# A change to a kernel

A Trainium2 kernel in raw Bass. Each change is traced through the code before it is run; then its result is given, and at the end why.

## The inputs

From the reference program:

~~~python
D_MODEL = 1024
BATCH = 1
SEQ = 1024
DEPTH = 1
DEC_BATCH = 8
DEC_SEQ = 1
PAST_LEN = 8192
PAGE_SIZE = 128
CHUNK = 128
GM_HEADS = 8
GM_DIM = D_MODEL // 2 // GM_HEADS
GM_WIDTH = GM_HEADS * GM_DIM
N_HEADS = 8
KV_HEADS = 2
HEAD_DIM = 64
GROUP = N_HEADS // KV_HEADS
WINDOW = 128
ATT_BLOCK = 128
ROPE_THETA = 10000.0
Q_WIDTH = N_HEADS * HEAD_DIM
KV_WIDTH = KV_HEADS * HEAD_DIM
D_FF = 3 * D_MODEL
CONV_W = 3
EPS = 1e-6
IN_WIDTH = 2 * GM_WIDTH + Q_WIDTH + 2 * KV_WIDTH + 2 * D_MODEL
kernel_name = 'hybrid_gmlp_swa_sink_convffn_step'
_drawn_inputs = setup_inputs
def setup_inputs(seed: int = 0) -> dict:
    key = jax.random.key(seed)
    ks = jax.random.split(key, 24)
    f32 = jnp.float32
    w_buf = min(WINDOW, PAST_LEN)
    nrm = lambda k, shape, s: jax.random.normal(k, shape, f32) * s
    return {
        'x_prompt': nrm(ks[0], (BATCH, SEQ, D_MODEL), 1.0),
        'x_sample': nrm(ks[1], (DEC_BATCH, DEC_SEQ, D_MODEL), 1.0),
        'cache_swa_k': nrm(ks[2], (DEPTH, DEC_BATCH, w_buf, KV_HEADS, HEAD_DIM), 1.0),
        'cache_swa_v': nrm(ks[3], (DEPTH, DEC_BATCH, w_buf, KV_HEADS, HEAD_DIM), 1.0),
        'state_ffn_conv': nrm(ks[4], (DEPTH, DEC_BATCH, CONV_W - 1, 2 * D_FF), 1.0),
        'g_mix': 1.0 + nrm(ks[5], (DEPTH, D_MODEL), 0.05),
        'w_in': nrm(ks[6], (DEPTH, D_MODEL, IN_WIDTH), D_MODEL ** -0.5),
        'ln_v_g': 1.0 + nrm(ks[7], (DEPTH, GM_WIDTH), 0.05),
        'ln_v_b': nrm(ks[8], (DEPTH, GM_WIDTH), 0.02),
        'w_s': nrm(ks[9], (DEPTH, GM_HEADS, CHUNK, CHUNK), CHUNK ** -0.5),
        'b_s': 1.0 + nrm(ks[10], (DEPTH, GM_HEADS, CHUNK), 0.1),
        'sinks': nrm(ks[11], (DEPTH, N_HEADS), 0.5),
        'w_pa': nrm(ks[12], (DEPTH, GM_WIDTH, D_MODEL), GM_WIDTH ** -0.5),
        'w_pb': nrm(ks[13], (DEPTH, Q_WIDTH, D_MODEL), Q_WIDTH ** -0.5),
        'w_o': nrm(ks[14], (DEPTH, D_MODEL, D_MODEL), D_MODEL ** -0.5),
        'g_ffn': 1.0 + nrm(ks[15], (DEPTH, D_MODEL), 0.05),
        'w_up': nrm(ks[16], (DEPTH, D_MODEL, 2 * D_FF), D_MODEL ** -0.5),
        'conv_w': nrm(ks[17], (DEPTH, CONV_W, 2 * D_FF), CONV_W ** -0.5),
        'conv_b': nrm(ks[18], (DEPTH, 2 * D_FF), 0.02),
        'w_down': nrm(ks[19], (DEPTH, D_FF, D_MODEL), D_FF ** -0.5),
        'g_final': 1.0 + nrm(ks[20], (D_MODEL,), 0.05),
    }
def setup_inputs(seed=0):
    import zlib
    import numpy as np
    out = dict(_drawn_inputs(seed))
    spreads = {}
    factors = {'ln_v_b': 2.959, 'sinks': 8.0, 'conv_b': 3.944}
    for name, (base, spread) in spreads.items():
        noise = np.random.default_rng([zlib.crc32(name.encode()), seed]).standard_normal(out[name].shape)
        drawn = base * np.exp(spread * noise) if base else spread * noise
        out[name] = __import__('jax').numpy.asarray(drawn.astype(out[name].dtype))
    for name, factor in factors.items():
        out[name] = (out[name] * factor).astype(out[name].dtype)
    return out
~~~

## The kernel

This version passes the check below. Parts that the changes do not touch are left out, as marked.

~~~python
import math
import numpy as np
import concourse.bass as bass
from concourse import mybir
F32 = mybir.dt.float32
F32R = mybir.dt.float32r
ALU = mybir.AluOpType
ACT = mybir.ActivationFunctionType
AX = mybir.AxisListType
P = 128
D = 1024
SEQ = 1024
NS = 8
T = SEQ + NS
NPC = 3
PC = T // NPC
KT = D // P
GMW = 512
NB = SEQ // P
HEADS, KVH, HD = 8, 2, 64
GRP = HEADS // KVH
SCALE = HD ** -0.5
DFF = 3 * D
EPS = 1e-6
NPAIR = DFF // P
GP = 4
NG = NPAIR // GP
ZW = 2 + SEQ + 3 * NS
CW = ZW - 2
CH = 8 * P
MASKED = -1.0e30
LAST_PC = (0, 416, 800, T)
LW = 416
X0 = 4 * P
C_GMV = 0
C_K, C_Q, C_V, C_U = 4, 5, 9, 10
C_G = 14
C_WO = 46
C_UP0 = 54
C_LOOP = 62
C_LAST = 62 + 12 * (NG - 1)
def build(nc, x_t, w_main, w_half, w_ffn, cols, rope, eye, lnv, ws_t, bs_t, ws_first, mask, sink_rows, sink_cols,
# ... lines 43 to 46 left out
    nc.alloc_sbuf_tensor("arena", [P, arena_bytes // 4], F32)
    row = T * 4
    R_H = base
    R_QY = R_H + 16 * row
    R_KV = R_QY + 8 * row
    R_M = R_KV + 4 * row
    R_YA = R_M + 8 * row
    R_RSTD = R_YA + 8 * row
    R_RAW = R_RSTD + row
    R_HL = R_RAW + 2 * CH * 4
    R_SMALL = R_HL + 4 * CH * 4
    small_at = [R_SMALL]
    def at(name, shape, dt, offset):
        return nc.alloc_sbuf_tensor_at(name, shape, dt, offset=offset)
    def small(name, shape, dt=F32):
        words = 1
        for s in shape[1:]:
            words *= s
        t = at(name, shape, dt, small_at[0])
        small_at[0] += (words * 4 + 31) // 32 * 32
        assert small_at[0] <= base + arena_bytes, small_at[0] - base - arena_bytes
        return t
# ... lines 69 to 81 left out
    Vh = at("Vh", [P, NB, P], F32R, R_KV + 2 * row)
    Vl = at("Vl", [P, NB, P], F32R, R_KV + 2 * row + NB * P * 4)
    ssq = at("ssq", [P, T], F32, R_KV)
    nsq = at("nsq", [P, T], F32, R_KV + row)
    nt = at("nt", [P, T], F32, R_KV + 2 * row)
    bsb = at("bsb", [P, 4, P], F32, R_KV)
    wsh = at("wsh", [P, HEADS, P], F32R, R_KV + row)
    wsl = at("wsl", [P, HEADS, P], F32R, R_KV + row + 4096)
# ... lines 90 to 96 left out
    R_SA = R_M + NB * GMW * 4 + 3072
# ... lines 98 to 104 left out
    MG = at("MG", [P, KT, T], F32, R_M)
# ... lines 106 to 110 left out
    U = at("U", [P, 4, T], F32, R_YA + 4 * row)
# ... lines 112 to 118 left out
    X1 = at("X1", [P, KT, T], F32, R_YA)
    rstd = at("rstd", [P, T], F32, R_RSTD)
# ... lines 121 to 128 left out
    R_Z = R_QY + 8 * row
# ... lines 130 to 132 left out
    R_WD = R_Z + 4 * 4224
# ... lines 134 to 136 left out
    R_PAR = R_WD + 4 * CH * 4
    cpar = at("cpar", [P, 2 * NPAIR, 4], F32, R_PAR)
    cst = at("cst", [P, 2 * NPAIR, NS, 2], F32, R_PAR + 768)
    cnew = at("cnew", [P, 2 * NPAIR, 2 + 2 * NS], F32, R_PAR + 768 + 3072)
    sqe = at("sqe", [P, 2, LW], F32, R_PAR + 768 + 3072 + 3456)
    assert R_PAR + 768 + 3072 + 3456 + 2 * LW * 4 <= R_YA
    R_N2 = R_Z
    nv2 = at("nv2", [P, LW], F32, R_N2)
    nsq2 = at("nsq2", [P, LW], F32, R_N2 + LW * 4)
    nt2 = at("nt2", [P, LW], F32, R_N2 + 2 * LW * 4)
    nsm = at("nsm", [P, T], F32, R_QY)
    ntm = at("ntm", [P, T], F32, R_QY + row)
    colsb = small("colsb", [P, 3, KT])
    ident = small("ident", [P, P])
    ones = small("ones", [P, P])
    vS = small("vS", [NS, P])
    mixS = small("mixS", [P, 4, NS])
    rtok = small("rtok", [P, NB + 1])
    mv = small("mv", [P, NB + 1, 2])
    lnr = small("lnr", [P, 3, NB + 1])
# ... lines 157 to 159 left out
    mx = small("mx", [P, 2, GRP])
    nm = small("nm", [P, 2, GRP])
    sm = small("sm", [P, 2, GRP])
    es = small("es", [P, 2, GRP])
# ... lines 164 to 166 left out
    PS = nc.alloc_psum_tensor("PS", [P, 8, 512], F32)
# ... lines 168 to 170 left out
    def thirds(ap):
        return ap.rearrange("p (c t) -> p c t", c=NPC)
    def pcs(p):
        return slice(p * PC, (p + 1) * PC)
    def blk(b):
        return slice(b * P, (b + 1) * P)
    def sem(name):
        return nc.alloc_semaphore(name)
    raw_full = [sem("raw_full0"), sem("raw_full1")]
    w_hi, w_lo, w_used = sem("w_hi"), sem("w_lo"), sem("w_used")
# ... lines 181 to 183 left out
    cols_in, small_in, rope_in, band_in = sem("cols_in"), sem("small_in"), sem("rope_in"), sem("band_in")
# ... lines 185 to 187 left out
    k_out, v_out, gm_out, s_out, y_out = sem("k_out"), sem("v_out"), sem("gm_out"), sem("s_out"), sem("y_out")
    ones_set, h_hi, h_lo, sq_done, ss_done = sem("ones_set"), sem("h_hi"), sem("h_lo"), sem("sq_done"), sem("ss_done")
    stat_done, v_done, root_done, rstd_done = sem("stat_done"), sem("v_done"), sem("root_done"), sem("rstd_done")
    tok_done, rt_done, rtok_done, gv_done = sem("tok_done"), sem("rt_done"), sem("rtok_done"), sem("gv_done")
    lnv_done, lns_done, ln_done, mixp_done, mix_done = (sem("lnv_done"), sem("lns_done"), sem("ln_done"),
                                                        sem("mixp_done"), sem("mix_done"))
    ln_sub, ln_mul = sem("ln_sub"), sem("ln_mul")
# ... lines 195 to 210 left out
    f_ev, z_rdy, c0_done, conv_done, cnew_done, gelu_done, g_done, g_hi, g_lo, dn_half = (
        sem("f_ev"), sem("z_rdy"), sem("c0_done"), sem("conv_done"), sem("cnew_done"), sem("gelu_done"),
        sem("g_done"), sem("g_hi"), sem("g_lo"), sem("dn_half"))
    last_mm, y_ev, sum_done, yg_done, y_done, y_done_p = (sem("last_mm"), sem("y_ev"), sem("sum_done"), sem("yg_done"),
                                                          sem("y_done"), sem("y_done_p"))
    dve_step, pool_step = sem("dve_step"), sem("pool_step")
    class Link:
        def __init__(self, eng, s):
            self.eng, self.s, self.n, self.off = eng, s, 0, 0
        def __call__(self, ins):
            self.n += 1
            ins.then_inc(self.s, 1)
            self.eng.wait_ge(self.s, self.off + self.n)
    def mm3(out, ah, al, bh, bl, first, last):
        nc.tensor.matmul(out, ah, bh, start=first, stop=False)
        nc.tensor.matmul(out, ah, bl, start=False, stop=False)
        return nc.tensor.matmul(out, al, bh, start=False, stop=last)
    F = lambda ap: ap.bitcast(F32)
    def load(sp, half, j, src, n=CH, wait=True):
        if wait:
            sp.wait_ge(w_lo, 2 * half + j - 1)
        sp.dma_start(raw[:, j, 0:n], src).then_inc(raw_full[j], 16)
    def split_hi(act, half, j, dst=None, n=CH, used=None):
        act.wait_ge(raw_full[j], 16 * half + 16)
        if used is None:
            used = 2 * half + j - 1
        if used is not False:
            act.wait_ge(w_used, used)
        nc.scalar.activation(Wh[:, j, 0:n] if dst is None else dst, raw[:, j, 0:n], ACT.Copy).then_inc(w_hi, 1)
    def split_lo(pool, half, j, dst=None, n=CH):
        h, l = (Wh[:, j, 0:n], Wl[:, j, 0:n]) if dst is None else dst
        pool.wait_ge(w_hi, 2 * half + j + 1)
        nc.gpsimd.tensor_tensor(l, raw[:, j, 0:n], F(h), ALU.subtract).then_inc(w_lo, 1)
    def gmv_dst(c):
        return (Wgh[:, 2 * c:2 * c + 2, :].rearrange("p k n -> p (k n)"),
                Wgl[:, 2 * c:2 * c + 2, :].rearrange("p k n -> p (k n)"))
    UNITS = 2 * NB
    QUARTERS = [4, 4] + [3] * 16
    FILL = [[4 + sum(QUARTERS[:i]) + n for n in range(QUARTERS[i])] for i in range(UNITS + 2)]
    U_END = [[i for i in range(UNITS + 2) if 4 * NPC * (t + 1) - 1 in FILL[i]][0] for t in range(4)]
    VN_ORDER = [0, 4, 5, 6, 7, 1, 2, 3]
    def filled(i):
        return [n // 4 for n in FILL[i] if n % 4 == 3 and n < 48]
    def halves(u):
        return u + 1 if u < 2 else 2 * u
    LAST_ORDER = [list(range(KT)), list(range(KT)), [1, 2, 3, 4, 5, 6, 7, 0]]
    LAST_ROOT = {(1, 3): 0, (2, 3): 1, (2, 7): 2}
    YP = 3
    def lcs(p):
        return slice(LAST_PC[p], LAST_PC[p + 1])
    def lw(p):
        return LAST_PC[p + 1] - LAST_PC[p]
    block_cm = nc.Block()
    block = block_cm.__enter__()
    @block.sync
    def _(sp):
        def x_load(k):
            sp.dma_start(x_raw[:, k, :], x_t[:, k, :]).then_inc(x_in[k], 16)
# ... lines 269 to 276 left out
        for c in (2, 3, 4, 5):
            load(sp, c // 2, c % 2, w_main[c])
        sp.wait_ge(w_used, 4)
        sp.dma_start(rope_sb[:, :, :], rope).then_inc(rope_in, 16)
        load(sp, 3, 0, w_main[6])
# ... lines 282 to 358 left out
    def _(act):
        A = nc.scalar.activation
# ... lines 361 to 367 left out
        act.wait_ge(x0_in, 16)
        A(Hh[:, 0, 0:X0], x_raw[:, 0, 0:X0], ACT.Copy, scale=colsb[:, 0, 0:1]).then_inc(h0_hi, 1)
        for k in range(KT):
            act.wait_ge(x_in[k], 16)
            c0 = X0 if k == 0 else 0
            A(Hh[:, k, c0:T], x_raw[:, k, c0:T], ACT.Copy, scale=colsb[:, 0, k:k + 1]).then_inc(h_hi, 1)
            if k == 0:
                act.wait_ge(raw_full[0], 16)
                A(Wgh[:, 1, :], raw[:, 0, GMW:CH], ACT.Copy).then_inc(w_hi, 1)
            elif k in (1, 3, 5):
                c = {1: 1, 3: 2, 5: 3}[k]
                split_hi(act, c // 2, c % 2, gmv_dst(c)[0], used=False)
            if k >= 3:
                act.wait_ge(ss_done, k - 2)
            A(ssq[:, :] if k == 0 else sqx[:, k % 2, :], x_raw[:, k, :], ACT.Square).then_inc(sq_done, 1)
        for c in (4, 5):
            split_hi(act, c // 2, c % 2, used=False)
        act.wait_ge(v_done, NPC)
        A(nsq[:, :], ssq[:, :], ACT.Sqrt).then_inc(root_done, 1)
        for t in range(NB + 1):
            n, bank = P if t < NB else NS, t % 7
            if t == 0:
                act.wait_ge(rtok_done, 2)
            if t < NB:
                act.wait_ge(tok_done, t + 1)
            else:
                act.wait_ge(w_used, 4)
            A(gv[0:n, t, :], PS[0:n, bank, :], ACT.Gelu_apprx_tanh, scale=rtok[0:n, t:t + 1]).then_inc(gv_done, 1)
        act.wait_ge(lnv_done, 1)
        A(lnr[:, 1, :], lnr[:, 0, :], ACT.Sqrt).then_inc(lns_done, 1)
        for n in range(6):
            split_hi(act, 3 + n // 2, n % 2)
# ... lines 400 to 414 left out
        def vn_round(b):
            A(vnh[:, b, :], vnf[:, b, :], ACT.Copy).then_inc(vn_hi, 1)
# ... lines 417 to 481 left out
        def ffn_in_hi(act, k):
            if k < 6:
                act.wait_ge(wo_done, 2 * KT + k + 2)
            else:
                act.wait_ge(w_used, C_UP0)
            A(Hh[:, k, :], X1[:, k, :], ACT.Copy, scale=colsb[:, 1, k:k + 1]).then_inc(h_hi, 1)
        def gate(q):
            act.wait_ge(g_ev, q + 1)
            A(sig[:, :], sig[:, :], ACT.Tanh, scale=0.5).then_inc(th_done, 1)
# ... lines 491 to 494 left out
        def merged_hi(p, k0, k1):
            A(MSh[p % 2][:, k0:k1, :], MG[:, k0:k1, pcs(p)], ACT.Copy, scale=0.5).then_inc(mg_hi, 1)
# ... lines 497 to 504 left out
        for w in range(NPC * KT):
# ... lines 506 to 515 left out
            act.wait_ge(x1_ev, w + 1)
            A(rstd[:, pcs(p)] if m == 0 else MG[:, m, pcs(p)], X1[:, m, pcs(p)], ACT.Square).then_inc(sq_done, 1)
            if w >= 18:
                ffn_in_hi(act, w - 18)
        for k in (6, 7):
            ffn_in_hi(act, k)
        act.wait_ge(v_done, 2 * NPC)
        A(nsm[:, :], rstd[:, :], ACT.Sqrt).then_inc(root_done, 1)
        act.wait_ge(par_in, 32)
        def after_a(pair):
            act.wait_ge(z_rdy, 2 * pair + 1)
            act.wait_ge(g_done, pair)
            A(ca[:, :], zb[0][:, 2:ZW], ACT.Identity, scale=cpar[:, bass.ds(2 * pair, 1), 2],
              bias=cpar[:, bass.ds(2 * pair, 1), 3]).then_inc(c0_done, 1)
        def after_b(pair, gated=True):
            act.wait_ge(conv_done, 2 * pair + 1)
            A(ca[:, :], ca[:, :], ACT.Gelu_apprx_tanh).then_inc(gelu_done, 1)
            act.wait_ge(z_rdy, 2 * pair + 2)
            act.wait_ge(g_lo, pair)
            A(cb[:, :], zb[1][:, 2:ZW], ACT.Identity, scale=cpar[:, bass.ds(2 * pair + 1, 1), 2],
              bias=cpar[:, bass.ds(2 * pair + 1, 1), 3]).then_inc(c0_done, 1)
            if gated:
                gate_hi(pair, None)
        def gate_hi(pair, slot):
            slot = gate_slot[0] if slot is None else slot
            act.wait_ge(g_done, pair + 1)
            A(Gh[:, slot, 0:SEQ], cb[:, 0:SEQ], ACT.Copy)
            A(Gh[:, slot, SEQ:T], cb[:, SEQ + 2:CW:3], ACT.Copy).then_inc(g_hi, 1)
# ... lines 544 to 564 left out
        for w in range(NPC * KT):
            p, i = w // KT, w % KT
            m = LAST_ORDER[p][i]
            X = X1[:, m, lcs(p)]
            act.wait_ge(y_ev, w + 1)
            if i >= 1 and w >= 3:
                act.wait_ge(sum_done, 7 * p + max(i - 2, 0))
            A(rstd[:, lcs(p)] if i == 0 else sqe[:, i % 2, 0:lw(p)], X, ACT.Square).then_inc(sq_done, 1)
            act.wait_ge(sq_done, KT + NPC * KT + w + 1)
            A(X, X, ACT.Copy, scale=colsb[:, 2, m:m + 1]).then_inc(yg_done, 1)
            if (p, i) in LAST_ROOT:
                q = LAST_ROOT[p, i]
                act.wait_ge(v_done, 2 * NPC + q + 1)
                A(nsq2[:, 0:lw(q)], nv2[:, 0:lw(q)], ACT.Sqrt).then_inc(root_done, 1)
    @block.gpsimd
    def _(pool):
        TT = nc.gpsimd.tensor_tensor
        def add_squares(p, i, own, sq, buf):
            pool.wait_ge(sq_done, sq)
            if i > 1:
                pool.wait_ge(ss_done, own)
            TT(rstd[:, pcs(p)], rstd[:, pcs(p)], buf, ALU.add).then_inc(ss_done, 1)
        for k in range(KT):
            if k == 0:
# ... lines 589 to 595 left out
            if k:
                pool.wait_ge(sq_done, k + 1)
                if k > 1:
                    pool.wait_ge(ss_done, k - 1)
                TT(ssq[:, :], ssq[:, :], sqx[:, k % 2, :], ALU.add).then_inc(ss_done, 1)
        for c in (4, 5):
            split_lo(pool, c // 2, c % 2)
        pool.wait_ge(gv_done, NB + 1)
        nc.gpsimd.memset(Qz[:, :, :], 0.0).then_inc(qz_zero, 1)
        pool.wait_ge(small_in, 96)
        for t in range(NB + 1):
            n = P if t < NB else NS
            pool.wait_ge(ln_sub, t + 1)
# ... lines 609 to 648 left out
        def keep_conv(tile, z, count):
            zs = z[:, SEQ + 2:ZW].rearrange("p (b c) -> p b c", c=3)
            pool.wait_ge(z_rdy, count)
            nc.gpsimd.tensor_copy(cnew[:, bass.ds(tile, 1), 0:2], z[:, SEQ:SEQ + 2].rearrange("p (a c) -> p a c", a=1))
            nc.gpsimd.tensor_copy(cnew[:, bass.ds(tile, 1), 2:2 + 2 * NS].rearrange("p a (b c) -> p (a b) c", c=2),
                                  zs[:, :, 1:3]).then_inc(cnew_done, 1)
        def gate_lo(pair, slot):
            pool.wait_ge(g_hi, pair + 1)
            TT(Gl[:, slot, 0:SEQ], cb[:, 0:SEQ], F(Gh[:, slot, 0:SEQ]), ALU.subtract)
            TT(Gl[:, slot, SEQ:T], cb[:, SEQ + 2:CW:3], F(Gh[:, slot, SEQ:T]), ALU.subtract).then_inc(g_lo, 1)
# ... lines 659 to 676 left out
                    if j % 2:
                        gate_lo(4 * g + 4 + (j - 4) // 2, (j - 4) // 2)
        for q in range(NPC):
            pool.wait_ge(rstd_done, 3 + q)
            pool.wait_ge(yg_done, KT * (q + 1))
            for m in range(KT - YP if q == 2 else 0, KT):
                TT(X1[:, m, lcs(q)], X1[:, m, lcs(q)], rstd[:, lcs(q)], ALU.mult).then_inc(y_done_p, 1)
    @block.vector
    def _(dve):
        V = nc.vector
        TT, STT, TS = V.tensor_tensor, V.scalar_tensor_tensor, V.tensor_scalar
        link = Link(dve, dve_step)
        def newton(v, s, t, out, step, steps):
            dve.wait_ge(step, steps)
            link(V.reciprocal(s, s))
            link(TT(t, s, s, ALU.mult))
            link(TT(t, t, v, ALU.mult))
            link(TS(t, t, -0.5, 1.5, ALU.mult, ALU.add))
            return TT(out, t, s, ALU.mult)
        def mean(v, bank, n):
            dve.wait_ge(stat_done, n + 1)
            w = v.shape[-1]
            TS(v, PS[:, bank, 0:w], 1.0 / D, EPS, ALU.mult, ALU.add).then_inc(v_done, 1)
        V.memset(ones[:, :], 1.0).then_inc(ones_set, 1)
        link(V.memset(mv[:, :, :], 1.0))
        dve.wait_ge(cols_in, 16)
        dve.wait_ge(x0_in, 16)
        dve.wait_ge(h0_hi, 1)
        STT(Hl[:, 0, 0:X0], x_raw[:, 0, 0:X0], colsb[:, 0, 0:1], F(Hh[:, 0, 0:X0]), ALU.mult, ALU.subtract)\
# ... lines 706 to 709 left out
            dve.wait_ge(h_hi, k + 1)
            STT(Hl[:, k, c0:T], x_raw[:, k, c0:T], colsb[:, 0, k:k + 1], F(Hh[:, k, c0:T]), ALU.mult, ALU.subtract)\
                .then_inc(h_lo, 1)
        for p in range(NPC):
            mean(ssq[:, pcs(p)], 5 + p, p)
        dve.wait_ge(v_done, NPC)
        newton(ssq[:, :], nsq[:, :], nt[:, :], rstd[:, :], root_done, 1).then_inc(rstd_done, 1)
        dve.wait_ge(rt_done, 1)
        V.tensor_copy(rtok[:, 0:NB], PS[:, 7, 0:NB]).then_inc(rtok_done, 1)
        V.tensor_copy(rtok[0:NS, NB:NB + 1], PS[0:NS, 7, NB:NB + 1]).then_inc(rtok_done, 1)
        for t in range(NB + 1):
            n = P if t < NB else NS
            dve.wait_ge(gv_done, t + 1)
            link(V.bn_stats(bst[0:n, t, :], gv[0:n, t, :]))
            link(V.bn_aggr(mv[0:n, t, :], bst[0:n, t, :]))
        TS(lnr[:, 0, :], mv[:, :, 1], EPS, None, ALU.add).then_inc(lnv_done, 1)
        dve.wait_ge(lnv_done, 1)
        link(newton(lnr[:, 0, :], lnr[:, 1, :], lnr[:, 2, :], lnr[:, 2, :], lns_done, 1))
        dve.wait_ge(small_in, 96)
        for t in range(NB + 1):
            n = P if t < NB else NS
# ... lines 731 to 737 left out
        link(TS(snk[:, 0, :], snk[:, 0, :], -1.0, None, ALU.mult))
        link(TS(snS[:, 0:1], snS[:, 0:1], -1.0, None, ALU.mult))
        dve.wait_ge(rope_in, 16)
        def tile_ev(n):
            dve.wait_ge(w_used, 5 + n)
            if n == 2:
                dve.wait_ge(k_out, 16)
            if n >= 2:
                dve.wait_ge(rot_hi, n - 1)
                dve.wait_ge(rot_lo, n - 1)
            TT(thirds(zt[:, n % 2, :]), PS[:, 3 * (n % 2):3 * (n % 2) + 3, 0:PC], rstd3, ALU.mult).then_inc(z_ev, 1)
        def rotated_lo(n):
            dve.wait_ge(rot_done, n + 1)
# ... lines 751 to 788 left out
        def fill_ev(f):
            t, p = f // NPC, f % NPC
            if p < 2:
                dve.wait_ge(u_done, 2 * t + p + 1)
            else:
                dve.wait_ge(w_used, C_U + t + 1)
            TT(U[:, t, pcs(p)], PS[:, f % 2, 0:PC], rstd[:, pcs(p)], ALU.mult).then_inc(u_ev, 1)
        def vn_rest(b):
            dve.wait_ge(vn_hi, VN_ORDER.index(b) + 1)
            TT(vnl[:, b, :], vnf[:, b, :], F(vnh[:, b, :]), ALU.subtract).then_inc(vn_lo, 1)
# ... lines 799 to 875 left out
        def gate_ev(q):
            dve.wait_ge(w_used, C_G + 1 + 2 * q)
            dve.wait_ge(p_ev, q)
            TT(thirds(sig[:, :]), PS[:, 0:3, 0:PC], rstd3, ALU.mult).then_inc(g_ev, 1)
        def branch_a(q):
            dve.wait_ge(th_done, q + 1)
            dve.wait_ge(w_used, C_G + 2 + 2 * q)
            STT(MGv[:, bass.ds(3 * q, 3), :], thirds(sig[:, :]), 1.0, PS[:, 3:6, 0:PC], ALU.add, ALU.mult)\
                .then_inc(p_ev, 1)
        def branch_b(q, m):
            dve.wait_ge(th_done, q + 1)
            dve.wait_ge(w_used, C_G + 2 + 2 * q)
            link(STT(thirds(sig[:, :]), thirds(sig[:, :]), 1.0, PS[:, 3:6, 0:PC], ALU.add, ALU.mult))
            TT(MGv[:, bass.ds(3 * m, 3), :], MGv[:, bass.ds(3 * m, 3), :], thirds(sig[:, :]), ALU.add)\
                .then_inc(p_ev, 1)
# ... lines 891 to 902 left out
        link.off = 0
        link.n = n0 + KT - 1
        def merged_lo(p, k0, k1, n):
            dve.wait_ge(mg_hi, n)
            STT(MSl[p % 2][:, k0:k1, :], MG[:, k0:k1, pcs(p)], 0.5, F(MSh[p % 2][:, k0:k1, :]),
                ALU.mult, ALU.subtract).then_inc(mg_lo, 1)
        def ffn_in_lo(k):
            dve.wait_ge(h_hi, KT + k + 1)
            STT(Hl[:, k, :], X1[:, k, :], colsb[:, 1, k:k + 1], F(Hh[:, k, :]), ALU.mult, ALU.subtract)\
                .then_inc(h_lo, 1)
# ... lines 913 to 916 left out
        for w in range(NPC * KT):
# ... lines 918 to 925 left out
            else:
                dve.wait_ge(w_used, C_UP0)
            TT(X1[:, m, pcs(p)], PS[:, w % 6, 0:PC], xr[:, w % 3, :], ALU.add).then_inc(x1_ev, 1)
            if w == 19:
                mean(rstd[:, pcs(0)], 6, NPC)
            if w >= 19:
                ffn_in_lo(w - 19)
        mean(rstd[:, pcs(1)], 7, NPC + 1)
        for k in (5, 6, 7):
            ffn_in_lo(k)
        mean(rstd[:, pcs(2)], 6, NPC + 2)
        dve.wait_ge(v_done, 2 * NPC)
        newton(rstd[:, :], nsm[:, :], ntm[:, :], rstd[:, :], root_done, 2).then_inc(rstd_done, 1)
        for i in range(2):
            link(V.memset(zb[i][:, 0:2], 0.0))
        dve.wait_ge(par_in, 32)
        def up_ev(s, tile, used, count):
            z = zb[s]
            zs = z[:, SEQ + 2:ZW].rearrange("p (b c) -> p b c", c=3)
            dve.wait_ge(w_used, used)
            dve.wait_ge(rstd_done, 2)
            if count is not None:
                dve.wait_ge(cnew_done, count)
            link(TT(thirds(z[:, 2:2 + T]), PS[:, 3 * s:3 * s + 3, 0:PC], rstd3, ALU.mult))
            TT(zs[:, :, 2:3].rearrange("p b c -> p (b c)"), PS[:, 3 * s + 2, PC - NS:PC], rstd[:, SEQ:T], ALU.mult)\
                .then_inc(f_ev, 1)
            V.tensor_copy(zs[:, :, 0:2], cst[:, bass.ds(tile, 1), :, :].rearrange("p a b c -> p (a b) c"))\
                .then_inc(z_rdy, 1)
        def conv(s, tile, count):
            z, c = zb[s], (ca, cb)[s]
            dve.wait_ge(z_rdy, count)
            dve.wait_ge(c0_done, count)
            link(STT(c[:, :], z[:, 1:ZW - 1], cpar[:, bass.ds(tile, 1), 1], c[:, :], ALU.mult, ALU.add))
            STT(c[:, :], z[:, 0:ZW - 2], cpar[:, bass.ds(tile, 1), 0], c[:, :], ALU.mult, ALU.add)\
                .then_inc(conv_done, 1)
        def gated(pair):
            dve.wait_ge(conv_done, 2 * pair + 2)
            dve.wait_ge(gelu_done, pair + 1)
            TT(cb[:, :], ca[:, :], cb[:, :], ALU.mult).then_inc(g_done, 1)
        def down_ev(m):
            s = m % 2
            X = X1v[:, 3 * m:3 * m + 3, :]
            TT(X, X, PS[:, 3 * s:3 * s + 3, 0:PC], ALU.add).then_inc(f_ev, 1)
# ... lines 969 to 974 left out
        with dve.Fori(0, NG - 1) as g:
            link.off = 16 * g
            for j in range(12):
                used = C_LOOP + 12 * g + j + 1
                if 2 <= j < 6:
                    dve.wait_ge(dn_half, 4 * g + j - 1)
                    down_ev(2 * (j - 2))
                    dve.wait_ge(w_used, used)
                    down_ev(2 * (j - 2) + 1)
                    continue
# ... lines 985 to 990 left out
        link.off = 0
        link.n = n0 + 16 * (NG - 1)
        def add_square(p, i):
            dve.wait_ge(sq_done, KT + NPC * KT + KT * p + i + 1)
            if i > 1:
                dve.wait_ge(sum_done, 7 * p + i - 1)
            TT(rstd[:, lcs(p)], rstd[:, lcs(p)], sqe[:, i % 2, 0:lw(p)], ALU.add).then_inc(sum_done, 1)
        for w in range(NPC * KT):
            p, i = w // KT, w % KT
            m = LAST_ORDER[p][i]
            dve.wait_ge(last_mm, w + 1)
            X = X1[:, m, lcs(p)]
            TT(X, X, PS[:, m, 0:lw(p)], ALU.add).then_inc(y_ev, 1)
            if i >= 2:
                add_square(p, i - 1)
            if i == KT - 1:
                add_square(p, i)
            if (p, i) in LAST_ROOT:
                q = LAST_ROOT[p, i]
                n = 2 * NPC + q
                mean(nv2[:, 0:lw(q)], (0, 0, 1)[q], n)
                dve.wait_ge(v_done, n + 1)
                newton(nv2[:, 0:lw(q)], nsq2[:, 0:lw(q)], nt2[:, 0:lw(q)], rstd[:, lcs(q)], root_done, 3 + q)\
                    .then_inc(rstd_done, 1)
        dve.wait_ge(rstd_done, 5)
        dve.wait_ge(yg_done, NPC * KT)
        for m in range(KT - YP):
            TT(X1[:, m, lcs(2)], X1[:, m, lcs(2)], rstd[:, lcs(2)], ALU.mult).then_inc(y_done, 1)
    @block.tensor
    def _(pe):
        MM = nc.tensor.matmul
        def block_of(slot, i):
            return Wh[:, slot, i * P:(i + 1) * P], Wl[:, slot, i * P:(i + 1) * P]
        def tile(s, slot, rh, rl, first=0, n=KT):
            for k in range(n):
                wh, wl = block_of(slot, first + k)
                for p in range(NPC):
                    last = mm3(PS[:, 3 * s + p, 0:PC], wh, wl, rh[:, k, pcs(p)], rl[:, k, pcs(p)], k == 0, k == n - 1)
            return last
        def gmv(t, k, bank):
            rows = blk(t) if t < NB else slice(SEQ, T)
            n = P if t < NB else NS
            return mm3(PS[0:n, bank, :], Hh[:, k, rows], Hl[:, k, rows], Wgh[:, k, :], Wgl[:, k, :],
                       k == 0, k == KT - 1)
# ... lines 1035 to 1038 left out
        for k in range(KT):
# ... lines 1040 to 1046 left out
            for t in range(4 if k == 0 else 0, 5):
                last = gmv(t, k, t)
                if k == KT - 1:
                    last.then_inc(tok_done, 1)
        pe.wait_ge(ones_set, 1)
        pe.wait_ge(ss_done, KT - 1)
        for p in range(NPC):
            MM(PS[:, 5 + p, 0:PC], ones[:, :], ssq[:, pcs(p)], start=True, stop=True).then_inc(stat_done, 1)
        for t in (5, 6):
            pe.wait_ge(v_done, t - 4)
            for k in range(KT):
                last = gmv(t, k, t)
            last.then_inc(tok_done, 1)
        pe.wait_ge(v_done, 3)
        pe.wait_ge(rstd_done, 1)
        for t in range(NB + 1):
            n = P if t < NB else NS
            last = MM(PS[0:n, 7, t:t + 1], rstd[0:1, t * P:t * P + n], ones[0:1, 0:1], start=True, stop=True)
        last.then_inc(rt_done, 1)
        for t in (7, 8):
            pe.wait_ge(gv_done, t - 6)
            for k in range(KT):
                last = gmv(t, k, t - 7)
            last.then_inc(*((tok_done, 1) if t == 7 else (w_used, 4)))
        for n in range(6):
            pe.wait_ge(w_lo, 5 + n)
            if n == 0:
                pe.wait_ge(gv_done, NB + 1)
            if n >= 2:
                pe.wait_ge(z_ev, n - 1)
            tile(n % 2, n % 2, Hh, Hl).then_inc(w_used, 1)
            if n == 1:
                pe.wait_ge(ln_done, NB + 1)
# ... lines 1080 to 1083 left out
        def scores(i):
            b, g = i // 2, i % 2
            rows = slice(64 * g, 64 * g + 64)
            lo = P if b == 0 else 0
            keys = slice((b - 1) * P + lo, (b + 1) * P)
            if i:
                pe.wait_ge(masked, i)
            for h in range(GRP):
                last = mm3(PS[:, 2 + h // 2, (h % 2) * 256 + lo:(h % 2) * 256 + 256],
                           QYh[rows, h, blk(b)], QYl[rows, h, blk(b)], kh[rows, keys], kl[rows, keys], True, True)
            last.then_inc(s_done, 1)
# ... lines 1095 to 1191 left out
        def gate_mm(q):
            pe.wait_ge(w_lo, C_G + 1 + 2 * q)
            pe.wait_ge(g_ev, q)
            tile(0, 0, Hh, Hl).then_inc(w_used, 1)
        def proj_mm(q, rh, rl):
            pe.wait_ge(w_lo, C_G + 2 + 2 * q)
            tile(1, 1, rh, rl, n=4).then_inc(w_used, 1)
# ... lines 1199 to 1208 left out
        def wo_rows(w, k0, k1):
            m, p = w % KT, w // KT
            for k in range(k0, k1):
                last = mm3(PS[:, w % 6, 0:PC], WOh[:, m, blk(k)], WOl[:, m, blk(k)], MSh[p % 2][:, k, :],
                           MSl[p % 2][:, k, :], k == 0, k == KT - 1)
            return last
# ... lines 1215 to 1237 left out
        for j in range(8):
# ... lines 1239 to 1243 left out
            for k in range(KT):
# ... lines 1245 to 1250 left out
                if (j, k) != (0, 5):
                    continue
                pe.wait_ge(ss_done, 7 * (NPC + 1))
                pe.wait_ge(v_done, NPC + 1)
                MM(PS[:, 6, 0:PC], ones[:, :], rstd[:, pcs(2)], start=True, stop=True).then_inc(stat_done, 1)
            last.then_inc(w_used, 1)
        with pe.Fori(0, NG - 1) as g:
            n = 0
            for j in range(12):
                pe.wait_ge(w_lo, C_LOOP + 12 * g + j + 1)
                if 2 <= j < 6:
                    if j == 2:
                        pe.wait_ge(g_lo, 4 * g + 4)
                    for h in range(2):
                        pe.wait_ge(f_ev, 16 * g + 7 + n)
                        tile(h, j % 2, Gh, Gl, first=GP * h, n=GP).then_inc(w_used if h else dn_half, 1)
                        n += 1
                else:
                    pe.wait_ge(f_ev, 16 * g + 7 + n)
                    tile(j % 2, j % 2, Hh, Hl).then_inc(w_used, 1)
                    n += 1
        assert n == 16
        def last_block(m, k):
            if m < 4:
                return block_of(m // 2, (m % 2) * GP + k)
            i = ((m % 2) * GP + k) * P
            return WDh[:, m // 2 - 2, i:i + P], WDl[:, m // 2 - 2, i:i + P]
        def last_tile(m, k, p):
            wh, wl = last_block(m, k)
            return mm3(PS[:, m, 0:lw(p)], wh, wl, Gh[:, k, lcs(p)], Gl[:, k, lcs(p)], k == 0, k == GP - 1)
        def last_stat(p, bank):
            pe.wait_ge(sum_done, 7 * (p + 1))
            MM(PS[:, bank, 0:lw(p)], ones[:, :], rstd[:, lcs(p)], start=True, stop=True).then_inc(stat_done, 1)
        pe.wait_ge(f_ev, 16 * (NG - 1) + 8)
        pe.wait_ge(g_lo, NPAIR - 1)
        pe.wait_ge(wd_lo, 2)
# ... lines 1287 to 1295 left out
        for p in (1, 2):
            for i, m in enumerate(LAST_ORDER[p]):
                pe.wait_ge(y_ev, KT * (p - 1) + LAST_ORDER[p - 1].index(m) + 1)
                if (p, m) == (2, 0):
                    pe.wait_ge(v_done, 2 * NPC + 2)
                for k in range(GP):
                    last = last_tile(m, k, p)
                last.then_inc(last_mm, 1)
                if i == 2:
                    pe.wait_ge(y_ev, KT + 1)
                    if p == 2:
                        pe.wait_ge(v_done, 2 * NPC + 1)
                    last_stat(p - 1, 0)
        pe.wait_ge(y_ev, 2 * KT + 1)
        last_stat(2, 1)
    block_cm.__exit__(None, None, None)
def tiles_of(w, cols=None):
    K, N = w.shape
    return np.ascontiguousarray(w.reshape(K // P, P, N // P, P).transpose(2, 1, 0, 3).reshape(N // P, P, K))
def kernel(**inputs):
# ... lines 1316 to 1345 left out
    cos = np.tile(np.cos(ang).astype(f).T, (4, 1))
    sin = np.sin(ang).astype(f).T
    rope = np.stack([cos, np.tile(np.concatenate([-sin, sin]), (2, 1))], axis=1)
# ... lines 1349 to 1359 left out
    ins = {
# ... lines 1361 to 1369 left out
        "sink_cols": np.tile(np.stack([sinks, sinks], axis=1), (NS, 1)),
# ... lines 1371 to 1381 left out
    for name, v in ins.items():
        arrays[f"in_{name}"] = np.ascontiguousarray(v)
        aps[name] = nc.dram_tensor(f"in_{name}", v.shape, F32, kind="ExternalInput").ap()
    for name, shape in outs.items():
        aps[name] = nc.dram_tensor(f"out_{name}", shape, F32, kind="ExternalOutput").ap()
# ... lines 1387 to 1399 left out
~~~

## The check

Each version is built for the chip and then run in the instruction-level simulator with its race detector on. The run must end, and the outputs must be finite and agree with the reference within bounds. A version can fail by a data race, a semaphore race, a deadlock, NaN or inf, wrong values, a read of memory that it has not written, or a refusal by the build. The simulator fills memory that was never written with NaN and refuses most reads of bytes that still belong to an earlier tile.

## Change 1, to the kernel above

~~~diff
--- before.py
+++ after.py
@@ -29,8 +29,8 @@
 CW = ZW - 2
 CH = 8 * P
 MASKED = -1.0e30
-LAST_PC = (0, 416, 800, T)
-LW = 416
+LAST_PC = (0, 384, 768, T)
+LW = 384
 X0 = 4 * P
 C_GMV = 0
 C_K, C_Q, C_V, C_U = 4, 5, 9, 10
@@ -82,8 +82,7 @@
     Vh = at("Vh", [P, NB, P], F32R, R_KV + 2 * row)
     Vl = at("Vl", [P, NB, P], F32R, R_KV + 2 * row + NB * P * 4)
     ssq = at("ssq", [P, T], F32, R_KV)
-    nsq = at("nsq", [P, T], F32, R_KV + row)
-    nt = at("nt", [P, T], F32, R_KV + 2 * row)
+    rdiag = at("rdiag", [P, NB + 1, P], F32, R_KV + row)
     bsb = at("bsb", [P, 4, P], F32, R_KV)
     wsh = at("wsh", [P, HEADS, P], F32R, R_KV + row)
     wsl = at("wsl", [P, HEADS, P], F32R, R_KV + row + 4096)
@@ -140,10 +139,7 @@
     cnew = at("cnew", [P, 2 * NPAIR, 2 + 2 * NS], F32, R_PAR + 768 + 3072)
     sqe = at("sqe", [P, 2, LW], F32, R_PAR + 768 + 3072 + 3456)
     assert R_PAR + 768 + 3072 + 3456 + 2 * LW * 4 <= R_YA
-    R_N2 = R_Z
-    nv2 = at("nv2", [P, LW], F32, R_N2)
-    nsq2 = at("nsq2", [P, LW], F32, R_N2 + LW * 4)
-    nt2 = at("nt2", [P, LW], F32, R_N2 + 2 * LW * 4)
+    dg = at("dg", [P, LW], F32, R_Z)
     nsm = at("nsm", [P, T], F32, R_QY)
     ntm = at("ntm", [P, T], F32, R_QY + row)
     colsb = small("colsb", [P, 3, KT])
@@ -188,7 +184,9 @@
     k_out, v_out, gm_out, s_out, y_out = sem("k_out"), sem("v_out"), sem("gm_out"), sem("s_out"), sem("y_out")
     ones_set, h_hi, h_lo, sq_done, ss_done = sem("ones_set"), sem("h_hi"), sem("h_lo"), sem("sq_done"), sem("ss_done")
     stat_done, v_done, root_done, rstd_done = sem("stat_done"), sem("v_done"), sem("root_done"), sem("rstd_done")
-    tok_done, rt_done, rtok_done, gv_done = sem("tok_done"), sem("rt_done"), sem("rtok_done"), sem("gv_done")
+    tok_done, gv_done = sem("tok_done"), sem("gv_done")
+    tsum_done, tmean_done, rtok_done, rdiag_done, bcast_done = (sem("tsum_done"), sem("tmean_done"), sem("rtok_done"),
+                                                                sem("rdiag_done"), sem("bcast_done"))
     lnv_done, lns_done, ln_done, mixp_done, mix_done = (sem("lnv_done"), sem("lns_done"), sem("ln_done"),
                                                         sem("mixp_done"), sem("mix_done"))
     ln_sub, ln_mul = sem("ln_sub"), sem("ln_mul")
@@ -211,6 +209,7 @@
     f_ev, z_rdy, c0_done, conv_done, cnew_done, gelu_done, g_done, g_hi, g_lo, dn_half = (
         sem("f_ev"), sem("z_rdy"), sem("c0_done"), sem("conv_done"), sem("cnew_done"), sem("gelu_done"),
         sem("g_done"), sem("g_hi"), sem("g_lo"), sem("dn_half"))
+    dg_done, bc_done, bc_copied = sem("dg_done"), sem("bc_done"), sem("bc_copied")
     last_mm, y_ev, sum_done, yg_done, y_done, y_done_p = (sem("last_mm"), sem("y_ev"), sem("sum_done"), sem("yg_done"),
                                                           sem("y_done"), sem("y_done_p"))
     dve_step, pool_step = sem("dve_step"), sem("pool_step")
@@ -255,11 +254,16 @@
         return u + 1 if u < 2 else 2 * u
     LAST_ORDER = [list(range(KT)), list(range(KT)), [1, 2, 3, 4, 5, 6, 7, 0]]
     LAST_ROOT = {(1, 3): 0, (2, 3): 1, (2, 7): 2}
+    LAST_BCAST = {(1, 5): 0, (2, 5): 1, (2, 7): 2}
+    LAST_BANK = (0, 0, 1)
     YP = 3
     def lcs(p):
         return slice(LAST_PC[p], LAST_PC[p + 1])
     def lw(p):
         return LAST_PC[p + 1] - LAST_PC[p]
+    def lb(p):
+        return (lw(p) + P - 1) // P
+    mx2, nm2, sm2, es2 = (t[:, :, :].rearrange("p a b -> p (a b)") for t in (mx, nm, sm, es))
     block_cm = nc.Block()
     block = block_cm.__enter__()
     @block.sync
@@ -382,12 +386,12 @@
             A(ssq[:, :] if k == 0 else sqx[:, k % 2, :], x_raw[:, k, :], ACT.Square).then_inc(sq_done, 1)
         for c in (4, 5):
             split_hi(act, c // 2, c % 2, used=False)
-        act.wait_ge(v_done, NPC)
-        A(nsq[:, :], ssq[:, :], ACT.Sqrt).then_inc(root_done, 1)
+        act.wait_ge(tmean_done, 1)
+        A(lnr[:, 1, :], lnr[:, 0, :], ACT.Sqrt).then_inc(root_done, 1)
         for t in range(NB + 1):
-            n, bank = P if t < NB else NS, t % 7
+            n, bank = (P, t) if t < NB else (NS, 3)
             if t == 0:
-                act.wait_ge(rtok_done, 2)
+                act.wait_ge(rtok_done, 1)
             if t < NB:
                 act.wait_ge(tok_done, t + 1)
             else:
@@ -519,7 +523,7 @@
                 ffn_in_hi(act, w - 18)
         for k in (6, 7):
             ffn_in_hi(act, k)
-        act.wait_ge(v_done, 2 * NPC)
+        act.wait_ge(v_done, NPC)
         A(nsm[:, :], rstd[:, :], ACT.Sqrt).then_inc(root_done, 1)
         act.wait_ge(par_in, 32)
         def after_a(pair):
@@ -574,8 +578,12 @@
             A(X, X, ACT.Copy, scale=colsb[:, 2, m:m + 1]).then_inc(yg_done, 1)
             if (p, i) in LAST_ROOT:
                 q = LAST_ROOT[p, i]
-                act.wait_ge(v_done, 2 * NPC + q + 1)
-                A(nsq2[:, 0:lw(q)], nv2[:, 0:lw(q)], ACT.Sqrt).then_inc(root_done, 1)
+                act.wait_ge(v_done, NPC + q + 1)
+                A(nm2[:, 0:lb(q)], mx2[:, 0:lb(q)], ACT.Sqrt).then_inc(root_done, 1)
+            if (p, i) in LAST_BCAST:
+                q = LAST_BCAST[p, i]
+                act.wait_ge(bc_done, q + 1)
+                A(rstd[:, lcs(q)], PS[:, LAST_BANK[q], 0:lw(q)], ACT.Copy).then_inc(bc_copied, 1)
     @block.gpsimd
     def _(pool):
         TT = nc.gpsimd.tensor_tensor
@@ -600,9 +608,14 @@
                 TT(ssq[:, :], ssq[:, :], sqx[:, k % 2, :], ALU.add).then_inc(ss_done, 1)
         for c in (4, 5):
             split_lo(pool, c // 2, c % 2)
+        pool.wait_ge(small_in, 96)
+        pool.wait_ge(rtok_done, 1)
+        for b in range(NB + 1):
+            n = P if b < NB else NS
+            last = nc.gpsimd.tensor_scalar(rdiag[:, b, 0:n], ident[:, 0:n], rtok[:, b:b + 1], None, ALU.mult)
+        last.then_inc(rdiag_done, 1)
         pool.wait_ge(gv_done, NB + 1)
         nc.gpsimd.memset(Qz[:, :, :], 0.0).then_inc(qz_zero, 1)
-        pool.wait_ge(small_in, 96)
         for t in range(NB + 1):
             n = P if t < NB else NS
             pool.wait_ge(ln_sub, t + 1)
@@ -677,7 +690,7 @@
                     if j % 2:
                         gate_lo(4 * g + 4 + (j - 4) // 2, (j - 4) // 2)
         for q in range(NPC):
-            pool.wait_ge(rstd_done, 3 + q)
+            pool.wait_ge(bc_copied, q + 1)
             pool.wait_ge(yg_done, KT * (q + 1))
             for m in range(KT - YP if q == 2 else 0, KT):
                 TT(X1[:, m, lcs(q)], X1[:, m, lcs(q)], rstd[:, lcs(q)], ALU.mult).then_inc(y_done_p, 1)
@@ -699,6 +712,7 @@
             TS(v, PS[:, bank, 0:w], 1.0 / D, EPS, ALU.mult, ALU.add).then_inc(v_done, 1)
         V.memset(ones[:, :], 1.0).then_inc(ones_set, 1)
         link(V.memset(mv[:, :, :], 1.0))
+        link(V.memset(lnr[:, :, :], 1.0))
         dve.wait_ge(cols_in, 16)
         dve.wait_ge(x0_in, 16)
         dve.wait_ge(h0_hi, 1)
@@ -710,15 +724,17 @@
             dve.wait_ge(h_hi, k + 1)
             STT(Hl[:, k, c0:T], x_raw[:, k, c0:T], colsb[:, 0, k:k + 1], F(Hh[:, k, c0:T]), ALU.mult, ALU.subtract)\
                 .then_inc(h_lo, 1)
-        for p in range(NPC):
-            mean(ssq[:, pcs(p)], 5 + p, p)
-        dve.wait_ge(v_done, NPC)
-        newton(ssq[:, :], nsq[:, :], nt[:, :], rstd[:, :], root_done, 1).then_inc(rstd_done, 1)
-        dve.wait_ge(rt_done, 1)
-        V.tensor_copy(rtok[:, 0:NB], PS[:, 7, 0:NB]).then_inc(rtok_done, 1)
-        V.tensor_copy(rtok[0:NS, NB:NB + 1], PS[0:NS, 7, NB:NB + 1]).then_inc(rtok_done, 1)
+        dve.wait_ge(tsum_done, 1)
+        TS(lnr[:, 0, 0:NB], PS[:, 7, 0:NB], 1.0 / D, EPS, ALU.mult, ALU.add)
+        TS(lnr[0:NS, 0, NB:NB + 1], PS[0:NS, 7, NB:NB + 1], 1.0 / D, EPS, ALU.mult, ALU.add).then_inc(tmean_done, 1)
+        dve.wait_ge(tmean_done, 1)
+        newton(lnr[:, 0, :], lnr[:, 1, :], lnr[:, 2, :], rtok[:, :], root_done, 1).then_inc(rtok_done, 1)
+        dve.wait_ge(rtok_done, 1)
         for t in range(NB + 1):
             n = P if t < NB else NS
+            if t == NB - 1:
+                dve.wait_ge(bcast_done, 1)
+                V.tensor_copy(thirds(rstd[:, :]), PS[:, 4:7, 0:PC]).then_inc(rstd_done, 1)
             dve.wait_ge(gv_done, t + 1)
             link(V.bn_stats(bst[0:n, t, :], gv[0:n, t, :]))
             link(V.bn_aggr(mv[0:n, t, :], bst[0:n, t, :]))
@@ -738,6 +754,7 @@
         link(TS(snk[:, 0, :], snk[:, 0, :], -1.0, None, ALU.mult))
         link(TS(snS[:, 0:1], snS[:, 0:1], -1.0, None, ALU.mult))
         dve.wait_ge(rope_in, 16)
+        dve.wait_ge(rstd_done, 1)
         def tile_ev(n):
             dve.wait_ge(w_used, 5 + n)
             if n == 2:
@@ -927,14 +944,14 @@
                 dve.wait_ge(w_used, C_UP0)
             TT(X1[:, m, pcs(p)], PS[:, w % 6, 0:PC], xr[:, w % 3, :], ALU.add).then_inc(x1_ev, 1)
             if w == 19:
-                mean(rstd[:, pcs(0)], 6, NPC)
+                mean(rstd[:, pcs(0)], 6, 0)
             if w >= 19:
                 ffn_in_lo(w - 19)
-        mean(rstd[:, pcs(1)], 7, NPC + 1)
+        mean(rstd[:, pcs(1)], 7, 1)
         for k in (5, 6, 7):
             ffn_in_lo(k)
-        mean(rstd[:, pcs(2)], 6, NPC + 2)
-        dve.wait_ge(v_done, 2 * NPC)
+        mean(rstd[:, pcs(2)], 6, 2)
+        dve.wait_ge(v_done, NPC)
         newton(rstd[:, :], nsm[:, :], ntm[:, :], rstd[:, :], root_done, 2).then_inc(rstd_done, 1)
         for i in range(2):
             link(V.memset(zb[i][:, 0:2], 0.0))
@@ -995,6 +1012,22 @@
             if i > 1:
                 dve.wait_ge(sum_done, 7 * p + i - 1)
             TT(rstd[:, lcs(p)], rstd[:, lcs(p)], sqe[:, i % 2, 0:lw(p)], ALU.add).then_inc(sum_done, 1)
+        def token_norm(q):
+            dve.wait_ge(stat_done, NPC + q + 1)
+            for b in range(lb(q)):
+                n = min(P, lw(q) - b * P)
+                last = TS(mx2[0:n, b:b + 1], PS[0:n, LAST_BANK[q], b:b + 1], 1.0 / D, EPS, ALU.mult, ALU.add)
+            last.then_inc(v_done, 1)
+            dve.wait_ge(v_done, NPC + q + 1)
+            newton(mx2[:, 0:lb(q)], nm2[:, 0:lb(q)], sm2[:, 0:lb(q)], es2[:, 0:lb(q)], root_done, 3 + q)\
+                .then_inc(rstd_done, 1)
+            dve.wait_ge(rstd_done, 3 + q)
+            if q:
+                dve.wait_ge(bc_done, q)
+            for b in range(lb(q)):
+                n = min(P, lw(q) - b * P)
+                last = TS(dg[:, b * P:b * P + n], ident[:, 0:n], es2[:, b:b + 1], None, ALU.mult)
+            last.then_inc(dg_done, 1)
         for w in range(NPC * KT):
             p, i = w // KT, w % KT
             m = LAST_ORDER[p][i]
@@ -1006,16 +1039,11 @@
             if i == KT - 1:
                 add_square(p, i)
             if (p, i) in LAST_ROOT:
-                q = LAST_ROOT[p, i]
-                n = 2 * NPC + q
-                mean(nv2[:, 0:lw(q)], (0, 0, 1)[q], n)
-                dve.wait_ge(v_done, n + 1)
-                newton(nv2[:, 0:lw(q)], nsq2[:, 0:lw(q)], nt2[:, 0:lw(q)], rstd[:, lcs(q)], root_done, 3 + q)\
-                    .then_inc(rstd_done, 1)
-        dve.wait_ge(rstd_done, 5)
+                token_norm(LAST_ROOT[p, i])
+        dve.wait_ge(bc_done, NPC)
         dve.wait_ge(yg_done, NPC * KT)
         for m in range(KT - YP):
-            TT(X1[:, m, lcs(2)], X1[:, m, lcs(2)], rstd[:, lcs(2)], ALU.mult).then_inc(y_done, 1)
+            TT(X1[:, m, lcs(2)], X1[:, m, lcs(2)], PS[:, LAST_BANK[2], 0:lw(2)], ALU.mult).then_inc(y_done, 1)
     @block.tensor
     def _(pe):
         MM = nc.tensor.matmul
@@ -1050,28 +1078,28 @@
                     last.then_inc(tok_done, 1)
         pe.wait_ge(ones_set, 1)
         pe.wait_ge(ss_done, KT - 1)
-        for p in range(NPC):
-            MM(PS[:, 5 + p, 0:PC], ones[:, :], ssq[:, pcs(p)], start=True, stop=True).then_inc(stat_done, 1)
-        for t in (5, 6):
-            pe.wait_ge(v_done, t - 4)
+        for b in range(NB + 1):
+            n = P if b < NB else NS
+            last = MM(PS[0:n, 7, b:b + 1], ssq[:, b * P:b * P + n], ones[:, 0:1], start=True, stop=True)
+        last.then_inc(tsum_done, 1)
+        for t in (5, 6, 7, 8):
+            if t == 7:
+                pe.wait_ge(tmean_done, 1)
+            if t == 8:
+                pe.wait_ge(rdiag_done, 1)
+                pe.wait_ge(gv_done, 7)
+                rd = rdiag[:, :, :].rearrange("p b t -> p (b t)")
+                for p in range(NPC):
+                    last = MM(PS[:, 4 + p, 0:PC], ones[:, :], rd[:, pcs(p)], start=True, stop=True)
+                last.then_inc(bcast_done, 1)
             for k in range(KT):
-                last = gmv(t, k, t)
-            last.then_inc(tok_done, 1)
-        pe.wait_ge(v_done, 3)
-        pe.wait_ge(rstd_done, 1)
-        for t in range(NB + 1):
-            n = P if t < NB else NS
-            last = MM(PS[0:n, 7, t:t + 1], rstd[0:1, t * P:t * P + n], ones[0:1, 0:1], start=True, stop=True)
-        last.then_inc(rt_done, 1)
-        for t in (7, 8):
-            pe.wait_ge(gv_done, t - 6)
-            for k in range(KT):
-                last = gmv(t, k, t - 7)
-            last.then_inc(*((tok_done, 1) if t == 7 else (w_used, 4)))
+                last = gmv(t, k, t if t < NB else 3)
+            last.then_inc(*((tok_done, 1) if t < NB else (w_used, 4)))
         for n in range(6):
             pe.wait_ge(w_lo, 5 + n)
-            if n == 0:
+            if n == 1:
                 pe.wait_ge(gv_done, NB + 1)
+                pe.wait_ge(rstd_done, 1)
             if n >= 2:
                 pe.wait_ge(z_ev, n - 1)
             tile(n % 2, n % 2, Hh, Hl).then_inc(w_used, 1)
@@ -1251,7 +1279,7 @@
                 if (j, k) != (0, 5):
                     continue
                 pe.wait_ge(ss_done, 7 * (NPC + 1))
-                pe.wait_ge(v_done, NPC + 1)
+                pe.wait_ge(v_done, 1)
                 MM(PS[:, 6, 0:PC], ones[:, :], rstd[:, pcs(2)], start=True, stop=True).then_inc(stat_done, 1)
             last.then_inc(w_used, 1)
         with pe.Fori(0, NG - 1) as g:
@@ -1278,9 +1306,16 @@
         def last_tile(m, k, p):
             wh, wl = last_block(m, k)
             return mm3(PS[:, m, 0:lw(p)], wh, wl, Gh[:, k, lcs(p)], Gl[:, k, lcs(p)], k == 0, k == GP - 1)
-        def last_stat(p, bank):
-            pe.wait_ge(sum_done, 7 * (p + 1))
-            MM(PS[:, bank, 0:lw(p)], ones[:, :], rstd[:, lcs(p)], start=True, stop=True).then_inc(stat_done, 1)
+        def last_stat(q):
+            pe.wait_ge(sum_done, 7 * (q + 1))
+            for b in range(lb(q)):
+                n = min(P, lw(q) - b * P)
+                c = LAST_PC[q] + b * P
+                last = MM(PS[0:n, LAST_BANK[q], b:b + 1], rstd[:, c:c + n], ones[:, 0:1], start=True, stop=True)
+            last.then_inc(stat_done, 1)
+        def last_bcast(q):
+            pe.wait_ge(dg_done, q + 1)
+            MM(PS[:, LAST_BANK[q], 0:lw(q)], ones[:, :], dg[:, 0:lw(q)], start=True, stop=True).then_inc(bc_done, 1)
         pe.wait_ge(f_ev, 16 * (NG - 1) + 8)
         pe.wait_ge(g_lo, NPAIR - 1)
         pe.wait_ge(wd_lo, 2)
@@ -1297,17 +1332,20 @@
             for i, m in enumerate(LAST_ORDER[p]):
                 pe.wait_ge(y_ev, KT * (p - 1) + LAST_ORDER[p - 1].index(m) + 1)
                 if (p, m) == (2, 0):
-                    pe.wait_ge(v_done, 2 * NPC + 2)
+                    pe.wait_ge(bc_copied, 2)
                 for k in range(GP):
                     last = last_tile(m, k, p)
                 last.then_inc(last_mm, 1)
                 if i == 2:
                     pe.wait_ge(y_ev, KT + 1)
                     if p == 2:
-                        pe.wait_ge(v_done, 2 * NPC + 1)
-                    last_stat(p - 1, 0)
+                        pe.wait_ge(bc_copied, 1)
+                    last_stat(p - 1)
+                if i == 4:
+                    last_bcast(p - 1)
         pe.wait_ge(y_ev, 2 * KT + 1)
-        last_stat(2, 1)
+        last_stat(2)
+        last_bcast(2)
     block_cm.__exit__(None, None, None)
 def tiles_of(w, cols=None):
     K, N = w.shape
~~~

### Trace

1. Hunks in order.
- Constants: `LAST_PC` becomes (0, 384, 768, 1032) and `LW` 384. Widths are 384, 384, 264.
- `nsq`, `nt` go. `rdiag` [P, 9, 128] F32 comes at R_KV + row.
- `nv2`, `nsq2`, `nt2` go. `dg` [P, 384] comes at R_Z.
- Semaphores: `rt_done` goes; `tsum_done`, `tmean_done`, `rdiag_done`, `bcast_done`, `dg_done`, `bc_done`, `bc_copied` come.
- `LAST_BCAST`, `LAST_BANK`, `lb`, and flat views of `mx`, `nm`, `sm`, `es`.
- ACT: first root on `lnr`, gelu banks t (3 for t = 8), FFN wait v_done 3, tail Sqrt on `mx2`, new copy of PSUM into `rstd`.
- Pool: `rdiag` built, `small_in` wait moved up, tail wait on `bc_copied`.
- DVE: `lnr` memset, token statistics, `rstd` copied from banks 4 to 6, `mean` indices 0 to 2, `token_norm`, final multiply reading PSUM.
- PE: per-token sums into bank 7, broadcast into banks 4 to 6, gmv banks, `gv_done` wait moved from n = 0 to n = 1, new `last_stat` and `last_bcast`.

2. Are all the `lnr` and `rtok` bytes defined? `TS(lnr[0:NS, 0, NB:NB + 1], ...)` fills eight rows of column 8. The other 120 rows come from `link(V.memset(lnr[:, :, :], 1.0))`, so Sqrt and `newton` see 1.0 there. `rtok[:, :]` is then written whole. The LN reuse of `lnr` starts after the DVE's own `dve.wait_ge(rtok_done, 1)`, and ACT rewrites column set 1 only after `lnv_done`. Defined and ordered.

3. Early PSUM by hand. gmv 0 to 4 use banks 0 to 4. The nine sums go to bank 7, columns 0 to 8, each with start and stop, so nothing accumulates across them. gmv 5 and 6 take banks 5 and 6. gmv 7 takes bank 7 after `pe.wait_ge(tmean_done, 1)`, which follows both DVE reads. Before t = 8, `gv_done` 7 means ACT has finished reading t = 0 to 6, so banks 4, 5, 6 and 3 are free for the broadcast and gmv 8. DVE then reads banks 4 to 6 while ACT reads 7 or 3: separate banks. Tile n = 0 writes banks 0 to 2, covered by the same `gv_done` 7. Tile n = 1 writes 3 to 5 after `gv_done` 9 and `rstd_done` 1. No conflict here.

4. Can that phase deadlock? `tsum_done` leads to `tmean_done`, ACT root, `rtok_done`, then Pool's `rdiag_done`. ACT's gelus 0 to 6 need `tok_done` 1 to 7, which PE gives through t = 6 before it blocks at t = 8. DVE blocks at t = 7 on `bcast_done`, which needs ACT and Pool only, not DVE's later `bn_stats`. The printed chain has no cycle. Pool's `small_in` wait now precedes `rdiag_done`. The issue of those DMAs stands in lines left out, so no finding can rest on it.

5. `rdiag` values: block b writes columns 128b to 128b + n. Block 8 writes 8 columns, 1024 to 1031. PE reads `rd[:, pcs(p)]` up to 1032 exactly. ones.T times the diagonal repeats each token's factor on all partitions. Pool's operands `ident`, `rtok`, `rdiag` are SBUF, as GpSimd needs. Bytes: 4608 from R_KV + row reaches 480 bytes into `Vh`'s place, which the printed `nsq` and `nt` also covered. K, V and mixing tiles come later, after `w_used` counts that PE raises following the broadcast; some of their writers are left out. Nothing printed conflicts.

6. Are counts consistent? `stat_done` loses three early increments; `mean` now waits 1, 2, 3, and `token_norm` 4, 5, 6. `v_done`: three from `mean`, then 4, 5, 6; ACT waits NPC + q + 1, the same. `root_done` is 1, 2, 3 + q. `rstd_done` is 1 from the copy, 2 from FFN, then 3 + q. `link.n` gains one for the memset; the printed resets use `n0`, whose assignment is left out. Consistent in the printed lines.

7. Tail, q = 0. PE after (1, 2) waits `y_ev` 9 (bank 0 evacuated) and `sum_done` 7, then writes bank 0, columns 0 to 2. DVE at (1, 3) waits `stat_done` 4, writes `mx2`, waits ACT's Sqrt, and writes `dg`. ACT at (1, 3) needs `sum_done` 8, given by DVE at (1, 2). PE after (1, 4) waits `dg_done` 1 and broadcasts into bank 0. ACT at (1, 5) waits `bc_done` 1 and copies. It goes forward.

8. Tail, q = 1. `pe.wait_ge(bc_copied, 1)` protects bank 0 before `last_stat(1)`. `dg` is rewritten after `dve.wait_ge(bc_done, 1)`. Tile (2, m = 0) reuses bank 0 after `bc_copied` 2. Rows of `mx2` column 2 beyond 8 in q = 2 keep q = 1 values, so they are finite, and `dg` for that block uses `ident[:, 0:8]`, whose later rows are zero. Closed by those lines.

9. Tail, q = 2. `last_stat(2)` writes bank 1 after `y_ev` 17, which is w = 16, m = 1, its evacuation. DVE reads it, `dg_done` reaches 3, and `last_bcast(2)` writes bank 1, columns 0 to 263, with `bc_done` 3. Who reads next? ACT at (2, 7): `act.wait_ge(bc_done, q + 1)`, then `A(rstd[:, lcs(q)], PS[:, LAST_BANK[q], 0:lw(q)], ACT.Copy)`. DVE: `dve.wait_ge(bc_done, NPC)`, `dve.wait_ge(yg_done, NPC * KT)`, then five multiplies reading `PS[:, LAST_BANK[2], 0:lw(2)]`.

10. Does `yg_done` 24 order the two? ACT raises it on the scaling of (2, 7), which ACT issues before its Sqrt and before the copy. It therefore says nothing about the copy. No wait on `bc_copied` 3 stands before the DVE multiplies; only Pool waits for it. Both engines sit at the same `bc_done` 3 and are released by one increment, so both read bank 1, all four quadrants, at once.

11. Is a read against a read harmless? The PSUM page of the Trainium skill says no: ScalarE reading while VectorE reads one bank and quadrant raises a collision, and the colliding reads return wrong data. In q = 0 and 1 only ACT reads the broadcast, and the early gelus that can run beside DVE's copy (t = 7 and 8) avoid the banks DVE copies. This pair is the only printed overlap of that kind.

12. Remaining places. Pool's tail multiplies read `rstd` from SBUF after `bc_copied` 3, on tiles m = 5 to 7, while DVE takes m = 0 to 4: disjoint. `sqe` at width 384 holds 264. The `lb` maximum is 3 of 8 columns. These close.

13. Weighing: values, counts and the wait chains hold in the printed code. The remaining fault is two engines reading bank 1 together after `bc_done` 3, met on practically every schedule because one increment releases both. The forecast is a PSUM bank conflict at the very end. The doubt is whether the detector counts a pair of reads; if it does not, the version should pass.

Verdict before the run: it fails with a data race (chance of passing: 45 in 100).

### Result

The version failed with a data race.

~~~text
PsumBankConflict: PSUM bank conflict (core 0): DVE READ(PS) and the earlier Activation READ(PS) both use PSUM bank 1, partitions 0-31, and nothing orders them: the earlier instruction is Activation instruction #565 and engine DVE is only synchronized with Activation instructions through #564.
Prior Instruction I-1526 : ACT Activation wait:S[bc_done]>=3 out=[dt.float32@rstd_99_set+768:[[1032, 128], [1, 264]]] in=[dt.float32@PS_set+512:[[4096, 128], [1, 264]], 0, 1, 0] func=ActivationFunctionType.Copy  update:S[bc_copied]++1
Current Instruction I-3681 : DVE TensorTensor wait:S[yg_done]>=24 out=[dt.float32@X1_98_set+768:[[8256, 128], [1, 264]]] in=[dt.float32@X1_98_set+768:[[8256, 128], [1, 264]], dt.float32@PS_set+512:[[4096, 128], [1, 264]]] op=AluOpType.mult  update:S[y_done]++1
~~~

## Trying a fix

Steps 9 to 11 found this. The earlier read is Activation #565, I-1526, the copy behind `bc_done` 3 that raises `bc_copied`; the current one is DVE I-3681, the multiply behind `yg_done` 24. DVE knows Activation only through #564. Its first wait must count the copy: `bc_copied` 3.

~~~diff
--- before.py
+++ after.py
@@ -1041,5 +1041,5 @@
             if (p, i) in LAST_ROOT:
                 token_norm(LAST_ROOT[p, i])
-        dve.wait_ge(bc_done, NPC)
+        dve.wait_ge(bc_copied, NPC)
         dve.wait_ge(yg_done, NPC * KT)
         for m in range(KT - YP):
~~~

`bc_copied` reaches 3 only when the third ACT copy completes, and that copy itself waits for `bc_done` 3, so DVE is ordered behind both the broadcast and the other read. ACT needs nothing from the final multiplies, so no cycle arises, and no count changes. Pool shares only reads of `rstd`. What remains is a wrong value or a left-out output wait that the early stop hid; that risk is small. Chance of passing: 90 in 100.

The patched version passed the check.

The run confirms that the new wait clears the message and that the outputs agree; the patched version was not run on a chip. It cures the fault: DVE still reads PSUM directly, but its five multiplies give up overlap with ACT's last copy. "Its first wait must count the copy" is too strong, since a separate bank per reader would also do. "Pool shares only reads of `rstd`" is false: those DVE multiplies read `PS[:, LAST_BANK[2], 0:lw(2)]`. The printed code shows no other place to mend.

## Why change 1 failed

The rule comes from the PSUM page of the Trainium skill: two engines may not access one bank and quadrant together, reads against reads included. Before the change, DVE alone read the tail statistics from PSUM, through `mean`, and the final multiplies took `rstd` from SBUF, behind `dve.wait_ge(rstd_done, 5)`.

A chip can be harmed too: where the two reads overlap in time, that page measured ScalarE-read against VectorE-read as `PSUM_COLLISION` with mostly wrong data. Not run here on a chip.

The trace in hindsight. The forecast was right, by the real cause. Steps 9 and 10 decided it, and they hold. Recounted: widths 384, 384 and 264; `rdiag` 4608 - 4128 = 480 bytes over; `y_ev` 17 is w = 16, m = 1; `stat_done` and `v_done` 4, 5, 6 for the tail; five DVE multiplies. Step 13's doubt, whether a pair of reads counts, is settled: the checker reports it. Steps 4, 5 and 6 leaned partly on left-out lines (the `small_in` DMAs, the later writers over `rdiag`, the assignment of `n0`); the patched version keeps those places and passes in the simulator. Step 4's "needs ACT and Pool only" is too narrow: PE raises `bcast_done`, and Pool's `rdiag` waits for the DVE's earlier `rtok_done`; neither closes a cycle. No second fault was named.

To carry over. When a change lets a second engine read a PSUM result directly, check that the two engines' reads lie in different banks or quadrants, or are ordered by a semaphore raised when the first read completes; a shared producer wait, or an increment the other engine issued before its read, does not order them.
